# A change to a kernel

A Trainium2 kernel in raw Bass. Each change is traced through the code before it is run; then its result is given, and at the end why.

## The inputs

From the reference program:

~~~python
D_MODEL = 1024
BATCH = 1
SEQ = 256
DEPTH = 2
GRID_W = 64
CTX_LEN = 256
N_MOD = 9
D_FF = 2816
EPS = 1e-6
ROPE_BASE = 10000.0
RET_WIDTH = D_MODEL // 2
RET_HEADS = 4
RET_HEAD_DIM = RET_WIDTH // RET_HEADS
RET_CHUNK = 128
S5_WIDTH = D_MODEL - RET_WIDTH
S5_GROUP = 16
S5_GROUPS = S5_WIDTH // S5_GROUP
S5_STATE = 64
S5_DT_MIN = 0.001
S5_DT_MAX = 0.1
AB_IN_WIDTH = 4 * RET_WIDTH + S5_WIDTH
NA_HEADS = 16
NA_HEAD_DIM = D_MODEL // NA_HEADS
NA_KH_MAX = 8
NA_KW = 16
NA_QBLOCK_W = 16
NA_KSPAN_W = 2 * NA_KW
NEG_INF = -1e30
kernel_name = "hybrid_retention_s5_natten_macaron_dit"
~~~

The reference program's inputs, by name, type and shape:

~~~text
x: float32 [1, 256, 1024]
c: float32 [1, 1024]
ctx: float32 [1, 256, 1024]
c_ctx: float32 [1024]
w_mod: float32 [2, 1024, 9216]
b_mod: float32 [2, 9216]
norm_g: float32 [2, 3, 1024]
ffn_w1: float32 [2, 2, 1024, 5632]
ffn_w2: float32 [2, 2, 2816, 1024]
w_in_ab: float32 [1, 1024, 2560]
w_out_ab: float32 [1, 1024, 1024]
ret_decay_logit: float32 [1, 2, 4]
s5_lam_re: float32 [1, 2, 32, 64]
s5_lam_im: float32 [1, 2, 32, 64]
s5_log_dt: float32 [1, 2, 32]
s5_b_re: float32 [1, 2, 32, 64, 16]
s5_b_im: float32 [1, 2, 32, 64, 16]
s5_c_re: float32 [1, 2, 32, 16, 64]
s5_c_im: float32 [1, 2, 32, 16, 64]
s5_d: float32 [1, 512]
s5_glu_w: float32 [1, 512, 512]
s5_glu_b: float32 [1, 512]
na_w_qkv: float32 [1, 1024, 3072]
na_w_o: float32 [1, 1024, 1024]
na_rpb: float32 [1, 16, 15, 31]
final_g: float32 [1024]
~~~

## The kernel

This version passes the check below. Parts that the changes do not touch are left out, as marked.

~~~python
from contextlib import ExitStack
import numpy as np
import concourse.bass as bass
from concourse import mybir
F32 = mybir.dt.float32
F32R = mybir.dt.float32r
ALU = mybir.AluOpType
ACT = mybir.ActivationFunctionType
AX = mybir.AxisListType
P = 128
D = 1024
KT = D // P
NCTX = 256
NLAT = 256
T = NCTX + NLAT
HALVES = ((0, 0, NCTX), (1, NCTX, T))
FF = 2816
BLOCKS = (12, 10)
N_MOD = 9
GRID_W = 64
NH = 16
# ... lines 22 to 35 left out
BASE, SIZE, ORDER = {}, {}, []
# ... lines 37 to 41 left out
TILES = _n
# ... lines 43 to 53 left out
PIECES = 12
# ... lines 55 to 59 left out
TWO_PI = float(np.nextafter(np.float32(2 * np.pi), np.float32(0)))
# ... lines 61 to 63 left out
C_IDENT, C_SWAP, C_COS, C_SIN, C_STEP, C_WINDOW = 0, 128, 256, 512, 768, 896
C_END = 960
# ... lines 66 to 92 left out
def weight_tiles(x):
    tiles = np.zeros((TILES, P, 2048), np.float32)
# ... lines 95 to 106 left out
    put("glu", column_tiles(x["s5_glu_w"][0], 256))
    put("ab_out", column_tiles(x["w_out_ab"][0], 256))
    qkv = column_tiles(x["na_w_qkv"][0], 256)
    for n, segment in enumerate(("na_q", "na_k", "na_v")):
# ... lines 111 to 113 left out
def laid_out(x):
    out = {"tiles": weight_tiles(x)}
# ... lines 116 to 140 left out
    p, hd, r, c = np.ogrid[0:P, 0:NH, 0:6, 0:GRID_W]
    at = hd * RELH * RELW + (5 - p // GRID_W + r) * RELW - 48 + p % GRID_W + c
    rpb = x["na_rpb"].reshape(-1)
# ... lines 144 to 149 stand in the diff
            return ctx.enter_context(nc.semaphore(name))
        def sbuf(name, shape, dt=F32, scope=ctx):
            return scope.enter_context(nc.sbuf_tensor(name, shape, dt))
        const = sbuf("const", [P, C_END])
# ... lines 154 to 178 left out
        scaled = sbuf("scaled", [P, 2, T])
        normed = sbuf("normed", [P, 2, T])
# ... lines 181 to 189 left out
        with ExitStack() as ffn:
            g_hi = sbuf("g_hi", [P, BLOCKS[0], T], F32R, ffn)
            g_lo = sbuf("g_lo", [P, BLOCKS[0], T], F32R, ffn)
            sil = sbuf("sil", [P, 2, T], F32, ffn)
            gated = sbuf("gated", [P, 2, T], F32, ffn)
# ... lines 195 to 202 left out
            out_t = sbuf("out_t", [P, KT, NLAT], F32, end)
        with ExitStack() as even:
# ... lines 205 to 211 stand in the diff
                wb = sbuf("wb", [P, 4, 2, 4, 32], F32, s5)
                kt = sbuf("kt", [P, 2, 2, P], F32, s5)
                prod = sbuf("prod", [P, 1024], F32, s5)
# ... lines 215 to 226 left out
            with ExitStack() as ret:
                decay = sbuf("decay", [P, 3, 2, 512], F32, ret)
                sig = sbuf("sig", [P, 4, T], F32, ret)
                hstd = sbuf("hstd", [P, 16], F32, ret)
                hrstd = sbuf("hrstd", [P, 16], F32, ret)
# ... lines 232 to 238 stand in the diff
        with ExitStack() as na:
            q_t = sbuf("q_t", [P, KT, NLAT], F32, na)
# ... lines 241 to 246 left out
            bias = sbuf("bias", [P, NH, 6, GRID_W], F32, na)
        const_in, ident_in, columns_in, cond_in = sem("const_in"), sem("ident_in"), sem("columns_in"), sem("cond_in")
        set_done = sem("set_done")
        cond_ready = sem("cond_ready")
        w_in = [sem("w_in0"), sem("w_in1")]
        hi_ready, lo_ready, hi_half = sem("hi_ready"), sem("lo_ready"), sem("hi_half")
        pe_done = sem("pe_done")
        ps_free = [sem("ps_free0"), sem("ps_free1")]
        mod_in = [sem("mod_in0"), sem("mod_in1")]
        h_in = [sem(f"h_in{n}") for n in range(KT // 2)]
        start_in = [sem(f"start_in{n}") for n in range(KT)]
        start_even, start_hi, start_lo = sem("start_even"), sem("start_hi"), sem("start_lo")
        start_product, start_copied, start_turned = sem("start_product"), sem("start_copied"), sem("start_turned")
        start_gain = sem("start_gain")
        mod_summed, mod_ready = sem("mod_summed"), sem("mod_ready")
        sil_ready, g_split = sem("sil_ready"), sem("g_split")
        sq_ready, sq_summed = sem("sq_ready"), sem("sq_summed")
        total_ready, std_ready = sem("total_ready"), sem("std_ready")
        rstd_ready, rstd_spread = sem("rstd_ready"), sem("rstd_spread")
        scaled_ready, a_hi_ready = sem("scaled_ready"), sem("a_hi_ready")
        a_ready, gain_ready = sem("a_ready"), sem("gain_ready")
        half_done, h_half, sq_part, half_summed = sem("half_done"), sem("h_half"), sem("sq_part"), sem("half_summed")
        open_hi, open_lo = sem("open_hi"), sem("open_lo")
        g_hi_ready, normed_lat = sem("g_hi_ready"), sem("normed_lat")
        dve_chain = sem("dve_chain")
        final_ready = sem("final_ready")
        s5_sem = {n: sem("s5_" + n) for n in (
            "rows", "loads", "skip", "act", "tanh", "sin", "b", "pads", "us_act", "wprod", "w", "cprod", "c", "present",
            "ang", "magic", "frac", "abs", "tables", "turned", "vt", "v", "kmm", "k", "rot", "z", "rates", "scan",
            "back", "x", "y", "gelu")}
        ret_sem = {n: sem("ret_" + n) for n in (
            "loads", "gam_in", "qk", "swapped", "rope", "gam", "exp1", "slope", "least", "cross", "exp2", "mask", "s", "p", "o",
            "osq", "kept", "gated", "sum", "std", "rstd", "spread", "mixed", "cast", "mix", "y_split", "ymix")}
        na_sem = {n: sem("na_" + n) for n in (
            "bias", "masked", "s", "added", "max", "exp", "recip", "scaled", "turned", "copied", "o",
            "hi", "mix")}
# ... lines 283 to 288 stand in the diff
        FFN_AT = [slice(t0, T) for t0 in FFN_T0[:3]] + [LAST_AT]
        NORM_T0 = (0, 0, 0, 0, 0, NCTX, NCTX)
        AFTER_NORM = ("ffn0.up0", "s5_in", "ffn1.up0", "ffn2.up0", "na_k", "ffn3.up0")
        def split_halves(segment, n):
            return n - BASE["ffn3.up0"] - 1 if segment.startswith("ffn3") else None
        def width(segment):
            if "down" in segment:
                return BLOCKS[int(segment[-1])] * P
            return 4 * 256 if segment == "glu" else 2048
        def g_base(segment):
            return 22 * int(segment[3]) + (BLOCKS[0] if segment.endswith("1") else 0)
# ... lines 300 to 322 left out
        NORM_BESIDE = {"ffn0.down1": 1, "ab_out": 2, "ffn1.down1": 3, "ffn2.down1": 4, "na_out": 5, "ffn3.down1": 6}
        def norm_first(norm):
            return 0 if norm == 0 else (KT - 1 if "down" in last_h_tile(norm) else KT - 2)
        def last_h_tile(norm):
            return {1: "ffn0.down1", 2: "ab_out", 3: "ffn1.down1", 4: "ffn2.down1", 5: "na_out", 6: "ffn3.down1"}[norm]
        vt = sq[:].rearrange("p s (n j) -> p s n j", n=4)
        rot = scaled[:].rearrange("p n (d r j) -> p n d r j", d=2, r=2)
        back = normed[:].rearrange("p n (d r j) -> p n d r j", d=2, r=2)
        zs = sq_acc[:].rearrange("p (d r j) -> p d r j", d=2, r=2)
        lgam = pt[:, 31, 0:8]
        log_rates = cond_k[:].rearrange("p k v -> p (k v)")
# ... lines 334 to 340 stand in the diff
        xs = stat[:].rearrange("p (n d r x) -> p n d r x", n=2, d=2, r=2)
        block = ctx.enter_context(nc.Block())
# ... lines 343 to 351 left out
        def piece_at(segment, it, slot):
            if segment == "ffn0.up0" and not early(it, 1) and not (isinstance(it, int) and it == 5):
                return 2 * it + slot - 2
            if segment == "ffn0.up1" and early(it, 2):
# ... lines 356 to 372 left out
        def c_products(engine, b, to, x):
            qd = slice(4 * b, 4 * b + 4)
            for n, (p, z) in enumerate(x):
                c = c_in[:, p, qd, :].rearrange("p c (a k) -> p c a k", a=1).broadcast_to([P, 4, 4, 16])
                l = pows[:, z, qd, :].rearrange("p c (n a) -> p c n a", a=1).broadcast_to([P, 4, 4, 16])
                ins = engine.tensor_tensor(to[n].rearrange("p (c n k) -> p c n k", c=4, n=4), c, l, ALU.mult)
# ... lines 379 to 388 left out
            return x[:, b % 2, 2 * ql:2 * ql + 2, :].rearrange("p d (a j) -> p d a j", a=1).broadcast_to([P, 2, 2, P])
        def mixer_loads(sp, segment):
# ... lines 391 to 399 stand in the diff
                sp.wait_ge(ret_sem["ymix"], 4)
                sp.dma_start(cond[:].rearrange("p v c -> p (v c)"), i["cond"]).then_inc(cond_in, 16)
            if segment in BIAS_BESIDE:
                sp.wait_ge(pe_done, BASE["na_k"])
                n = 8 * BIAS_BESIDE.index(segment)
                sp.dma_start(bias[:, n:n + 8].rearrange("p h r c -> p (h r c)"), i["na_bias"][:, n * 384:(n + 8) * 384]
                             ).then_inc(na_sem["bias"], 16)
        @block.sync
        def _(sp):
# ... lines 409 to 419 left out
                src = i["tiles"][bass.ds(n, 1), :, 0:size].rearrange("a p c -> (a p) c")
                sp.dma_start(w_raw[:, slot, 0:size], src).then_inc(w_in[slot], 16)
            def store_piece(p):
                sp.wait_ge(piece_hi, p + 1)
                sp.dma_start(parts[bass.ds(p, 1), 0].rearrange("a p c -> (a p) c"), piece_high.bitcast(F32)).then_inc(piece_stored, 16)
                sp.wait_ge(piece_lo, p + 1)
                sp.dma_start(parts[bass.ds(p, 1), 1].rearrange("a p c -> (a p) c"), piece_low.bitcast(F32)).then_inc(piece_stored, 16)
# ... lines 427 to 437 left out
            def retention_input():
                fetch_weights(BASE["ret_in"] + 1, 2048, 1)
                sp.wait_ge(piece_stored, 32 * PIECES)
# ... lines 441 to 444 left out
                        sp.dma_start(w_raw[:, j - 2, 0:width("glu")], i["tiles"][BASE["glu"] + j - 2, :, 0:width("glu")]
                                     ).then_inc(w_in[j - 2], 16)
            def body(segment, it, last):
                for slot in range(2):
                    n = BASE[segment] + 2 * it + slot
                    if segment == "glu" and slot == 0:
                        continue
                    if early(n, 1):
                        pass
                    elif not (last and slot):
                        fetch_weights(n + 1, width(segment), 1 - slot)
                    elif segment_of(BASE[segment] + SIZE[segment]):
                        fetch_weights(n + 1, width(segment_of(BASE[segment] + SIZE[segment])), 0)
                    fetch_mod(segment, it, slot)
                    p = piece_at(segment, it, slot)
                    if p is not None:
                        if not early(p, 1) and not (isinstance(p, int) and p == 8):
                            store_piece(p - 1)
                        load_piece(p)
                    elif segment == "ffn0.up0" and not early(it, 5) and slot == 0:
# ... lines 465 to 470 stand in the diff
            sp.dma_start(columns[:], i["columns"]).then_inc(columns_in, 16)
# ... lines 472 to 474 left out
            sp.dma_start(const[:, C_IDENT:C_IDENT + P], i["const"][:, C_IDENT:C_IDENT + P]).then_inc(ident_in, 16)
# ... lines 476 to 482 left out
            sp.dma_start(const[:, P:C_END], i["const"][:, P:C_END]).then_inc(const_in, 16)
            sp.dma_start(cond[:].rearrange("p v c -> p (v c)"), i["cond"]).then_inc(cond_in, 16)
            for segment in ORDER:
# ... lines 486 to 491 stand in the diff
                if segment == "ffn0.up0":
                    sp.wait_ge(mod_ready, FIRST_UNITS)
                if segment == "ffn0.down1":
                    sp.wait_ge(mod_ready, 32)
                    sp.dma_start(b_raw[:].rearrange("p n c k -> p (n c k)"), i["s5_b"]).then_inc(s5_sem["loads"], 16)
                    sp.dma_start(c_in[:].rearrange("p n c k -> p (n c k)"), i["s5_c"]).then_inc(s5_sem["loads"], 16)
                peeled = segment in ("ffn0.up0", "ffn0.up1")
                if peeled:
# ... lines 500 to 505 stand in the diff
                if its > 1:
                    body(segment, its - 1, True)
# ... lines 508 to 512 left out
        def _(act):
            passed = [0]
            def split_hi(n, size, slot, count=1, half=None):
# ... lines 516 to 519 left out
                if half is not None:
                    nc.scalar.activation(w_hi[:, slot, 0:b], w_raw[:, slot, 0:b], ACT.Copy).then_inc(hi_half, 1)
                nc.scalar.activation(w_hi[:, slot, b:size], w_raw[:, slot, b:size], ACT.Copy).then_inc(hi_ready, count)
            def piece_to_high(p):
                if p is not None:
# ... lines 525 to 527 left out
                    else:
                        act.wait_ge(piece_stored, 32 * p)
                    nc.scalar.activation(piece_high, piece_raw, ACT.Copy).then_inc(piece_hi, 1)
            def up(segment):
                t0 = FFN_T0[int(segment[3])]
                opens = segment in AFTER_NORM
                def finish(it, slot):
                    act.wait_ge(pe_done, BASE[segment] + 2 * it + slot + 1)
                    nc.scalar.activation(sil[:, slot, t0:T], ps[slot][:, 0, t0:T], ACT.Silu).then_inc(sil_ready, 1)
                    act.wait_ge(ps_free[slot], BASE[segment] // 2 + it + 1)
                    g = g_hi[:, bass.ds(2 * it + slot, 1), FFN_AT[int(segment[3])]].rearrange("p a t -> p (a t)")
                    nc.scalar.activation(g, gated[:, slot, t0:T], ACT.Copy).then_inc(g_hi_ready, 1)
                def body(it, last):
                    for slot in range(2):
                        nxt = width(segment) if not (last and slot) else width(segment_of(BASE[segment] + SIZE[segment]))
                        split_hi(BASE[segment] + 2 * it + slot + 1, nxt, 1 - slot,
                                 half=split_halves(segment, BASE[segment] + 2 * it + slot + 1))
                        finish(it, slot)
                        piece_to_high(piece_at(segment, it, slot))
                if opens:
# ... lines 548 to 550 left out
                    if segment in ("ffn0.up0", "ffn1.up0"):
                        act.wait_ge(cond_in, 16 if segment == "ffn0.up0" else 32)
# ... lines 553 to 572 left out
            def down(segment):
                nxt = segment_of(BASE[segment] + SIZE[segment])
                k_norm = NORM_BESIDE.get(segment)
                tiles = SIZE[segment]
                def step(t, slot, first=False):
                    if segment == "ab_out" and t == 0:
                        pass
                    elif not (isinstance(t, int) and t == tiles - 1):
                        split_hi(BASE[segment] + t + 1, width(segment), 1 - slot, half=split_halves(segment, BASE[segment] + t + 1))
                    elif nxt:
                        split_hi(BASE[segment] + t + 1, width(nxt), 0, half=split_halves(segment, BASE[segment] + t + 1))
                    if k_norm and not first:
                        if "down" in segment:
                            square(k_norm, t - 1, 1 - slot)
# ... lines 587 to 598 stand in the diff
                    with act.Fori(1, tiles // 2 - 1) as it:
                        for slot in range(2):
# ... lines 601 to 608 stand in the diff
            def halved_norm(k_norm):
                n = BASE[AFTER_NORM[k_norm]]
                last = range(norm_first(k_norm), KT)
# ... lines 612 to 620 left out
                def root(half):
                    act.wait_ge(total_ready, PART_BASE[k_norm] + half + 1)
                    nc.scalar.activation(std[:, 2 * half:2 * half + 2], total[:, 2 * half:2 * half + 2], ACT.Sqrt,
                                         bias=eps[:, 0:1]).then_inc(std_ready, 1)
                def high(k, half):
                    b, e = HALVES[half][1:]
                    act.wait_ge(scaled_ready, made(k_norm, k, half))
                    nc.scalar.activation(a_hi[:, k, b:e], ahead[k % 4][:, b:e], ACT.Identity,
                                         bias=modv[:, col(k_norm, 0) + k, half:half + 1]).then_inc(a_hi_ready, 1)
# ... lines 630 to 637 left out
                nc.scalar.activation(w_hi[:, 1, 0:1024], w_raw[:, 1, 0:1024], ACT.Copy).then_inc(open_hi, 1)
# ... lines 639 to 641 left out
                nc.scalar.activation(w_hi[:, 1, 1024:2048], w_raw[:, 1, 1024:2048], ACT.Copy).then_inc(hi_ready, 1)
# ... lines 643 to 645 left out
            def norm(k_norm):
# ... lines 647 to 660 left out
                for k in range(KT):
                    act.wait_ge(scaled_ready, KT * PART_BASE[k_norm] + k + 1)
                    nc.scalar.activation(a_hi[:, k, LAST_AT], ahead[k % 4][:, NCTX:T], ACT.Identity,
                                         bias=modv[:, col(k_norm, 0) + k, 1:2]).then_inc(a_hi_ready, 1)
            def begin():
                def start_rows(m):
# ... lines 667 to 669 left out
                    nc.scalar.activation(start_row[:, m % 2, :], bank[m % 2][:, 0:2 * P], ACT.Copy).then_inc(start_copied, 1)
# ... lines 671 to 675 left out
                for n in range(KT // 2):
# ... lines 677 to 679 left out
                    nc.scalar.activation(scaled[:, n % 2, :], h[:, 2 * n, :], ACT.Square).then_inc(start_even, 1)
                act.wait_ge(total_ready, 1)
                nc.scalar.activation(std[:], total[:], ACT.Sqrt, bias=eps[:, 0:1]).then_inc(std_ready, 1)
                start_rows(0)
                act.wait_ge(w_in[0], 16)
                nc.scalar.activation(w_hi[:, 0, 0:512], w_raw[:, 0, 0:512], ACT.Copy).then_inc(start_hi, 1)
                nc.scalar.activation(w_hi[:, 0, 512:2048], w_raw[:, 0, 512:2048], ACT.Copy).then_inc(hi_ready, 1)
                for k in range(KT):
                    act.wait_ge(scaled_ready, k + 1)
                    act.wait_ge(start_gain, k + 1)
                    for half, b, e in HALVES:
                        ins = nc.scalar.activation(a_hi[:, k, b:e], scaled[:, k % 2, b:e], ACT.Identity,
                                                   bias=modv[:, k, half:half + 1], scale=gain[:, half, k:k + 1])
# ... lines 693 to 695 left out
                    nc.scalar.activation(normed[:, k % 2, NCTX:T], scaled[:, k % 2, NCTX:T], ACT.Identity,
                                         bias=modv[:, k, 1:2], scale=gain[:, 1, k:k + 1]).then_inc(normed_lat, 1)
# ... lines 698 to 700 left out
                    if p is not None:
                        if p == 0:
                            act.wait_ge(w_in[1], 16)
# ... lines 704 to 709 stand in the diff
                    act.wait_ge(S["act"], 1)
                    nc.scalar.activation(q_("t"), q_("r"), ACT.Tanh, scale=0.5).then_inc(S["tanh"], 1)
                if t == 1:
                    act.wait_ge(S["act"], 2)
                    nc.scalar.activation(q_("t"), q_("a"), ACT.Tanh, scale=0.5).then_inc(S["tanh"], 1)
                    nc.scalar.activation(q_("sin"), q_("u"), ACT.Sin, scale=TWO_PI).then_inc(S["sin"], 1)
                    nc.scalar.activation(q_("shalf"), q_("u"), ACT.Sin, scale=TWO_PI / 2).then_inc(S["sin"], 1)
                if t == 2:
                    act.wait_ge(ret_sem["gam"], 1)
                    nc.scalar.activation(lg[1], lg[0], ACT.Exp, scale=-1.0).then_inc(ret_sem["exp1"], 1)
                if t == 3:
                    act.wait_ge(ret_sem["exp1"], 1)
                    nc.scalar.activation(lg[2], lg[1], ACT.Ln, bias=ones[:, 0:1]).then_inc(ret_sem["exp1"], 1)
            def mixer0():
                S, R = s5_sem, ret_sem
# ... lines 725 to 736 left out
                def evacuate(j):
# ... lines 738 to 740 left out
                    if j < 4:
                        nc.scalar.activation(qk[:, 2 * j:2 * j + 2, :], p[:, :, :], ACT.Copy).then_inc(R["qk"], 1)
                    elif j < 6:
                        nc.scalar.activation(vtok[:, :, (j - 4) * 256:(j - 3) * 256],
                                             p.rearrange("p a (b c) -> p (a b) c", b=2), ACT.Copy).then_inc(ps_free[j % 2], 1)
# ... lines 746 to 767 left out
                def scan_rates(pair):
                    if pair >= 2:
                        act.wait_ge(S["scan"], pair - 1)
                    for d in range(2):
                        ins = nc.scalar.activation(rates[:, pair % 2, d, :, 1:P],
                                                   ones[:, 1:P].rearrange("p (a j) -> p a j", a=1).broadcast_to([P, 2, P - 1]), ACT.Copy,
                                                   scale=r4[:, 2 * pair + d:2 * pair + d + 1])
                    ins.then_inc(S["rates"], 1)
                def sines(b):
# ... lines 777 to 780 left out
                    nc.scalar.activation(tcos[:, b % 2], tcos[:, b % 2], ACT.Sin, bias=half_pi[:, 0:1],
                                         scale=-TWO_PI).then_inc(S["tables"], 1)
                def turned(pair):
                    act.wait_ge(S["turned"], pair + 1)
                    nc.scalar.activation(vt[:, pair % 2].rearrange("p a b -> p (a b)"), bank[1 + pair % 2][:],
                                         ACT.Copy).then_inc(S["vt"], 1)
                def kernel_rows(pair):
                    b, ql = pair // 2, pair % 2
                    act.wait_ge(S["kmm"], 2 * b + 2)
                    if pair >= 4:
                        act.wait_ge(S["y"], pair - 3)
                    for s in range(4):
                        at = 32 * (3 - s)
                        ins = nc.scalar.activation(kt[32 * s:32 * s + 32, b % 2, ql, :],
                                                   ps_sum[32 * ql:32 * ql + 32, at:at + P], ACT.Copy)
                    ins.then_inc(S["k"], 1)
                def gelu(pair):
# ... lines 798 to 800 left out
                        ins = nc.scalar.activation(y[32 * q:32 * q + 32, m, t::4],
                                                   bank[0][32 * t:32 * t + 32, q * P:(q + 1) * P], ACT.Gelu_apprx_tanh)
# ... lines 803 to 808 stand in the diff
                sines(0)
# ... lines 810 to 826 stand in the diff
                    nc.scalar.activation(heads[:, hd, :], ps_sum[:], ACT.Copy).then_inc(R["kept"], 1)
                def sigmoids(j):
                    act.wait_ge(pe_done, BASE["glu"] + j + 1)
                    for m in range(2):
                        ins = nc.scalar.activation(sig[:, 2 * j + m, :], glu_to[j][m], ACT.Sigmoid,
                                                   bias=glu_b[:, 2 * j + m:2 * j + m + 1])
                    ins.then_inc(ps_free[j], 1)
# ... lines 834 to 841 stand in the diff
                    if b < 7:
                        angles(b + 1)
# ... lines 844 to 852 stand in the diff
                    if b < 5:
                        evacuate(b + 1)
                    if b < 7:
                        sines(b + 1)
# ... lines 857 to 869 stand in the diff
                keep(1)
                keep(2)
# ... lines 872 to 876 left out
                nc.scalar.activation(hstd[:], bank[1][:, 0:16], ACT.Sqrt, bias=eps[:, 0:1], scale=D / P).then_inc(R["std"], 1)
                for hd in range(4):
                    act.wait_ge(R["mixed"], hd + 1)
                    nc.scalar.activation(a_hi[:, 4 + hd, :], heads[:, hd, :], ACT.Copy).then_inc(R["cast"], 1)
# ... lines 881 to 947 left out
        def _(dve):
# ... lines 949 to 991 left out
            def up(segment):
# ... lines 993 to 1002 left out
                def body(it, last):
                    for slot in range(2):
                        nxt = width(segment) if not (last and slot) else width(segment_of(BASE[segment] + SIZE[segment]))
                        def between():
                            if not early(2 * it + slot, 1):
                                low(2 * it + slot - 1, 1 - slot)
                            split_lo(BASE[segment] + 2 * it + slot + 1, nxt, 1 - slot,
                                     half=split_halves(segment, BASE[segment] + 2 * it + slot + 1))
                        mod_beside(segment, it, slot, between)
                        gating(it, slot)
                        piece_to_low(piece_at(segment, it, slot))
# ... lines 1014 to 1020 left out
                if segment in ("ffn0.up0", "ffn1.up0"):
                    dve.wait_ge(cond_ready, 2 if segment == "ffn0.up0" else 3)
# ... lines 1023 to 1037 left out
            def down(segment):
                f, b = int(segment[3]), int(segment[-1])
                if b == 0:
                    dve.wait_ge(mod_ready, (col(NORM_OF[f], 2) + KT) // 2)
                    for v in range(2):
                        ins = nc.vector.tensor_scalar(gate[:, v, :], modv[:, col(NORM_OF[f], 2):col(NORM_OF[f], 2) + KT, v],
                                                      0.5, None, ALU.mult)
                    link(ins)
                nxt = segment_of(BASE[segment] + SIZE[segment])
                def body(it, last):
                    for slot in range(2):
                        n = BASE[segment] + 2 * it + slot
                        def between():
                            if not (last and slot):
                                split_lo(n + 1, width(segment), 1 - slot, half=split_halves(segment, n + 1))
# ... lines 1053 to 1065 stand in the diff
                    with dve.Fori(0, SIZE[segment] // 2 - 1) as it:
                        body(it, False)
                body(SIZE[segment] // 2 - 1, True)
            def halved_norm(k_norm):
                n = BASE[AFTER_NORM[k_norm]]
                g = (k_norm // 3) * 24 + (k_norm % 3) * KT
                def residual_half(half):
                    b, e = HALVES[half][1:]
                    for k in range(norm_first(k_norm), KT):
                        ins = nc.vector.scalar_tensor_tensor(
                            h[:, k, b:e], closing_to(k_norm, k - norm_first(k_norm), half), gate[:, half, k:k + 1],
                            h[:, k, b:e], ALU.mult, ALU.add)
                    ins.then_inc(h_half if half == 0 else ps_free[1], 1)
                def root_mean_half(half):
# ... lines 1080 to 1084 left out
                    nc.vector.tensor_reduce(total[:, 2 * half:2 * half + 2], parts[:, 2 * half:2 * half + 2], AX.X,
                                            ALU.add).then_inc(total_ready, 1)
                    dve.wait_ge(std_ready, PART_BASE[k_norm] + half + 1)
                    nc.vector.reciprocal(rstd[:, 2 * half:2 * half + 2], std[:, 2 * half:2 * half + 2]).then_inc(rstd_ready, 1)
                def scale(k, half):
# ... lines 1090 to 1092 left out
                    nc.vector.scalar_tensor_tensor(ahead[k % 4][:, b:e], h[:, k, b:e], gain[:, half, k:k + 1],
                                                   bank[half][:, b:e], ALU.mult, ALU.mult).then_inc(scaled_ready, 1)
                def low(k, half):
                    b, e = HALVES[half][1:]
                    dve.wait_ge(a_hi_ready, made(k_norm, k, half))
                    nc.vector.scalar_tensor_tensor(a_lo[:, k, b:e], ahead[k % 4][:, b:e],
                                                   modv[:, col(k_norm, 0) + k, half:half + 1],
                                                   a_hi[:, k, b:e].bitcast(F32), ALU.add, ALU.subtract).then_inc(a_ready, 1)
# ... lines 1101 to 1134 left out
            def norm(k_norm):
# ... lines 1136 to 1147 left out
                def scale(k):
# ... lines 1149 to 1166 left out
            def begin():
                def scale(k):
# ... lines 1169 to 1177 left out
                def parameters(k):
# ... lines 1179 to 1183 left out
                    nc.vector.tensor_scalar(gain[:, :, k], modv[:, KT + k, :], 1.0, gains[:, k:k + 1],
                                            ALU.add, ALU.mult).then_inc(start_gain, 1)
# ... lines 1186 to 1203 left out
                for k in range(KT):
# ... lines 1205 to 1211 left out
                    if k < KT - 2:
                        scale(k + 2)
# ... lines 1214 to 1223 left out
            def root_mean(k_norm):
                t0 = NORM_T0[k_norm]
                dve.wait_ge(sq_summed, KT * (k_norm + 1))
                parts = ps_sum[:, 0:4 * (3 if k_norm else KT // 2)].rearrange("p (n t) -> p t n", t=4)
# ... lines 1228 to 1233 stand in the diff
                def tt(o, a, b, op):
                    link(nc.vector.tensor_tensor(q_(o), q_(a), q_(b), op))
# ... lines 1236 to 1240 left out
                def nearest(o, a):
                    ts(o, a, MAGIC, ALU.add)
# ... lines 1243 to 1264 left out
                if tile == 1:
# ... lines 1266 to 1276 left out
                    dve.wait_ge(ret_sem["gam_in"], 16)
                    link(nc.vector.tensor_scalar(lg[2], lgam, -1.0, None, mul))
                    nc.vector.tensor_tensor(lg[0], lgam, lg[2], ALU.max).then_inc(ret_sem["gam"], 1)
# ... lines 1280 to 1307 left out
                if tile == 4:
                    power(2, 1, 1)
                    power(3, 2, 1)
                    dve.wait_ge(ret_sem["exp1"], 2)
# ... lines 1312 to 1314 left out
                    nc.vector.tensor_scalar(lg[5], lg[3], 256.0, None, mul).then_inc(ret_sem["gam"], 1)
# ... lines 1316 to 1330 left out
                if tile == 6:
                    dve.wait_ge(S["loads"], 32)
# ... lines 1333 to 1337 left out
                if tile == 7:
# ... lines 1339 to 1342 left out
                    nc.vector.tensor_tensor(b_in[:, 1], b4[2], b4[3], add).then_inc(S["b"], 1)
            def mixer0():
# ... lines 1345 to 1350 stand in the diff
                    for q in range(2, 4):
                        for s in range(4):
# ... lines 1353 to 1359 left out
                def build_w(b):
# ... lines 1361 to 1372 left out
                    if b:
                        dve.wait_ge(S["kmm"], 2 * b)
# ... lines 1375 to 1393 left out
                def rotate(pair):
# ... lines 1395 to 1404 left out
                    if pair:
                        dve.wait_ge(S["back"], pair)
                    dve.wait_ge(S["rates"], pair + 1)
                    nc.vector.tensor_tensor_scan(sq_acc[:], rates[:, slot].rearrange("p d r j -> p (d r j)"), scaled[:, 0],
                                                 0.0, mul, add).then_inc(S["scan"], 1)
                def turn_back(pair):
# ... lines 1411 to 1414 left out
                    nc.vector.tensor_tensor(back[:, 1], zs[:, :, ::-1, :], table(tsin, pair), mul).then_inc(S["back"], 1)
                    dve.wait_ge(S["back"], pair + 1)
# ... lines 1417 to 1421 left out
                def rope(j):
                    for m in range(2):
# ... lines 1424 to 1428 left out
                        nc.vector.tensor_tensor(x, x, p, add).then_inc(R["rope"] if m == 0 else ps_free[j % 2], 1)
# ... lines 1430 to 1434 left out
                for b in range(8):
# ... lines 1436 to 1439 left out
                    if b == 6:
                        split_lo(base + 8, width("glu"), 0, 7)
                    rotate(2 * b + 1)
                    turn_back(2 * b + 1)
                    if b < 7:
                        fraction(b + 1)
# ... lines 1446 to 1465 stand in the diff
                    for t in range(2):
# ... lines 1467 to 1471 left out
                def gated_head(hd):
                    dve.wait_ge(R["kept"], hd + 1)
                    nc.vector.tensor_tensor(heads[:, hd, :], heads[:, hd, :], gs[:, hd, :], mul).then_inc(R["gated"], 1)
                def y_mix(j):
                    dve.wait_ge(ps_free[j], (BASE["glu"] + j) // 2 + 1)
                    for m in (2 * j, 2 * j + 1):
# ... lines 1478 to 1484 stand in the diff
                for m in range(4):
                    ins = nc.vector.tensor_copy(a_hi[:, 4 + m, :], y[:, m, :])
                link(ins)
                for m in range(4):
# ... lines 1489 to 1498 stand in the diff
                weigh(3)
# ... lines 1500 to 1507 left out
                dve.wait_ge(pe_done, BASE["glu"] + 2)
                dve.wait_ge(R["gated"], 4)
# ... lines 1510 to 1599 left out
            for k in range(KT):
                nc.vector.scalar_tensor_tensor(out_t[:, k, :], h[:, k, NCTX:T], gains[:, 48 + k:49 + k],
                                               ps_sum[:, NCTX:T], ALU.mult, ALU.mult).then_inc(final_ready, 1)
        @block.gpsimd
        def _(pool):
            def add_squares(k_norm):
                t0 = NORM_T0[k_norm]
                pool.wait_ge(sq_summed, KT * k_norm)
                for k in range(1, KT - 2):
# ... lines 1609 to 1611 left out
                    nc.gpsimd.tensor_tensor(sq_acc[:, t0:T], sq[:, 0, t0:T] if k == 1 else sq_acc[:, t0:T],
                                            sq[:, k % 2, t0:T], ALU.add).then_inc(sq_summed, 2 if k == 1 else 1)
            def mixer0():
                S = s5_sem
                add_squares(1)
                pool.wait_ge(S["b"], 2)
# ... lines 1618 to 1623 stand in the diff
                add_squares(4)
# ... lines 1625 to 1636 left out
        def _(pe):
# ... lines 1638 to 1645 left out
            def up(segment):
                t0 = FFN_T0[int(segment[3])]
                def body(it):
                    for slot in range(2):
                        pe.wait_ge(lo_ready, BASE[segment] + 2 * it + slot + 1)
                        pe.wait_ge(ps_free[slot], BASE[segment] // 2 + it)
                        w = [x[:, slot].rearrange("p (k h f) -> p k h f", k=KT, h=2) for x in (w_hi, w_lo)]
                        for k in range(KT):
                            for m in range(2):
                                mm = three(ps[slot][:, m, t0:T], [x[:, k, m] for x in w],
                                           (a_hi[:, k, FFN_AT[int(segment[3])]], a_lo[:, k, FFN_AT[int(segment[3])]]),
                                           k == 0, k == KT - 1)
                        mm.then_inc(pe_done, 1)
# ... lines 1659 to 2180 left out
~~~

## The check

Each version is built for the chip and then run in the instruction-level simulator with its race detector on. The run must end, and the outputs must be finite and agree with the reference within bounds. A version can fail by a data race, a semaphore race, a deadlock, NaN or inf, wrong values, a read of memory that it has not written, or a refusal by the build. The simulator fills memory that was never written with NaN and refuses most reads of bytes that still belong to an earlier tile.

## Change 1, to the kernel above

~~~diff
--- before.py
+++ after.py
@@ -144,6 +144,7 @@
     out["na_bias"] = rpb[np.clip(at, 0, rpb.size - 1)].reshape(P, NH * 6 * GRID_W)
     return {n: np.ascontiguousarray(a) for n, a in out.items()}
 def program(nc, i, out):
+    masks = nc.dram_tensor("masks", (4, P, 1024), F32, kind="Internal").ap()
     parts = nc.dram_tensor("parts", (PIECES, 2, P, 1024), F32, kind="Internal").ap()
     with ExitStack() as ctx:
         def sem(name):
@@ -205,7 +206,7 @@
             us = sbuf("us", [P, 16, P], F32, even)
             qk = sbuf("qk", [P, 8, T], F32, even)
             vtok = sbuf("vtok", [P, 4, 512], F32, even)
-            lag = sbuf("lag", [P, 512], F32, even)
+            sbuf("even_gap", [P, 512], F32, even)
             with ExitStack() as s5:
                 tcos = sbuf("tcos", [P, 2, 4, P], F32, s5)
                 tsin = sbuf("tsin", [P, 2, 4, P], F32, s5)
@@ -232,7 +233,6 @@
                 sbuf("gap", [P, 5632 - 3072 - 2048 - 32], F32, ret)
                 gs = sbuf("gs", [P, 4, T], F32, ret)
                 scores = sbuf("scores", [P, 4, T], F32, ret)
-                cross = sbuf("cross", [P, 3, 512], F32, ret)
         heads = us[:].rearrange("p (m q) j -> p m (q j)", m=4)
         y = cond[:].rearrange("p v (a j) -> p (v a) j", a=2)
         pt = stat[:, 0:1024].rearrange("p (n c) -> p n c", c=32)
@@ -283,6 +283,8 @@
         out_stored = sem("out_stored")
         piece_in, piece_hi, piece_lo, piece_stored = sem("piece_in"), sem("piece_hi"), sem("piece_lo"), sem("piece_stored")
         parts_in = [sem("parts_in0"), sem("parts_in1")]
+        mask_kept = [sem(f"mask_kept{n}") for n in range(4)]
+        mask_in = [sem(f"mask_in{n}") for n in range(4)]
         NORM_OF = (0, 2, 3, 5)
         FFN_T0 = (0, 0, 0, NCTX)
         LAST_AT = slice(112, 112 + NLAT)
@@ -334,7 +336,8 @@
         lg = [pt[:, 31, 8 * n:8 * n + 8] for n in range(1, 4)] + [log_rates[:, 0:8], log_rates[:, 8:16], columns[:, C_COND:C_COND + 8]]
         prob = [scaled[:, 0], scaled[:, 1], normed[:, 0], normed[:, 1]]
         decay_of = [sq[:]] + [decay[:, n] for n in range(3)]
-        cross_of = [prod[:, 0:512]] + [cross[:, n] for n in range(3)]
+        lag, across = normed[:, 0, :], normed[:, 1, :]
+        mask_of = [sil, gated, scaled, sil]
         ahead = [scaled[:, 0], scaled[:, 1], normed[:, 0], normed[:, 1]]
         hsq = [sq[:, 0], sq[:, 1], normed[:, 0], normed[:, 1]]
         spread_to = [bank[2], bank[0], bank[3], bank[1]]
@@ -391,9 +394,11 @@
             if segment == "ffn0.down0":
                 sp.dma_start(pt[:, 0:3, :].rearrange("p a c -> p (a c)"), i["s5_rows"]).then_inc(s5_sem["rows"], 16)
                 sp.dma_start(lgam, i["decay"]).then_inc(ret_sem["gam_in"], 16)
+            if segment == "ffn0.down1":
+                sp.wait_ge(piece_stored, 32 * PIECES)
+                sp.dma_start(lag, i["lags"]).then_inc(ret_sem["loads"], 16)
             if segment == "ret_in":
                 sp.wait_ge(pe_done, BASE["s5_in"])
-                sp.dma_start(lag[:], i["lags"]).then_inc(ret_sem["loads"], 16)
                 sp.wait_ge(s5_sem["b"], 2)
                 sp.dma_start(skip[:].rearrange("p q c -> p (q c)"), i["s5_skip"]).then_inc(s5_sem["skip"], 16)
             if segment == "ffn1.up0":
@@ -465,6 +470,12 @@
                         store_piece(7)
                     elif segment == "ffn0.up1" and early(it, 3) and slot == 0:
                         store_piece(PIECES - 1)
+            def keep_mask(hd):
+                sp.wait_ge(ret_sem["mask"], hd + 1)
+                sp.dma_start(masks[hd], mask_of[hd][:].rearrange("p n t -> p (n t)")).then_inc(mask_kept[hd], 16)
+            def load_mask(hd):
+                sp.wait_ge(mask_kept[hd], 16)
+                sp.dma_start(decay_of[hd].rearrange("p n t -> p (n t)"), masks[hd]).then_inc(mask_in[hd], 16)
             def fetch_start(m):
                 sp.dma_start(start_w[:, m].rearrange("p k c -> p (k c)"), i["w_start"][m].rearrange("p k c -> p (k c)")
                              ).then_inc(start_in[m], 16)
@@ -486,6 +497,8 @@
                 mixer_loads(sp, segment)
                 if segment == "ret_in":
                     retention_input()
+                    sp.wait_ge(s5_sem["v"], 16)
+                    load_mask(0)
                     continue
                 its = SIZE[segment] // 2
                 body(segment, 0, its == 1)
@@ -500,6 +513,20 @@
                     body(segment, 1, False)
                 if segment == "ffn0.up1":
                     body(segment, 2, False)
+                if segment == "ffn0.down1":
+                    body(segment, 1, False)
+                    keep_mask(0)
+                    body(segment, 2, False)
+                    keep_mask(1)
+                    body(segment, 3, True)
+                    keep_mask(2)
+                    keep_mask(3)
+                    continue
+                if segment == "glu":
+                    sp.wait_ge(s5_sem["back"], 16)
+                    sp.wait_ge(s5_sem["kmm"], 16)
+                    for hd in range(1, 4):
+                        load_mask(hd)
                 if its > 2:
                     with sp.Fori(3 if segment == "ffn0.up1" else 2 if peeled else 1, its - 1) as it:
                         body(segment, it, False)
@@ -587,12 +614,19 @@
                         else:
                             for m in range(2):
                                 square(k_norm, 2 * t - 2 + m, m)
-                if segment == "ffn0.down1":
+                if segment == "ffn0.down0":
+                    for t in range(tiles):
+                        step(t, t % 2, t == 0)
+                        if t % 2:
+                            prepare(t // 2)
+                elif segment == "ffn0.down1":
                     act.wait_ge(piece_stored, 32 * PIECES)
                     for t in range(tiles):
                         step(t, t % 2, t == 0)
-                        if t < tiles - 1:
-                            prepare(t + 1)
+                        if 1 <= t < 5:
+                            exponentials(t - 1)
+                        if t < 4:
+                            slopes(t)
                 elif "down" in segment:
                     step(0, 0, True)
                     step(1, 1)
@@ -601,8 +635,6 @@
                             step(2 * it + slot, slot)
                     step(tiles - 2, 0)
                     step(tiles - 1, 1)
-                    if segment == "ffn0.down0":
-                        prepare(0)
                 else:
                     for t in range(tiles):
                         step(t, t % 2, t == 0)
@@ -704,6 +736,24 @@
                         c = slice(512 * p, 512 * p + 512)
                         nc.scalar.activation(w_hi[:, 1, c], w_raw[:, 1, c], ACT.Copy).then_inc(hi_ready if p == 3 else start_hi, 1)
                 nc.scalar.activation(warm[:], eps[:], ACT.Silu)
+            def slopes(hd):
+                R = ret_sem
+                if hd == 0:
+                    act.wait_ge(g_split, BLOCKS[0] + BLOCKS[1])
+                    act.wait_ge(R["loads"], 16)
+                    act.wait_ge(R["gam"], 2)
+                if hd == 3:
+                    act.wait_ge(mask_kept[0], 16)
+                nc.scalar.activation(mask_of[hd][:, 0, :], lag, ACT.Copy, scale=lg[4][:, 4 + hd:5 + hd]).then_inc(R["slope"], 1)
+            def exponentials(hd):
+                R = ret_sem
+                if hd:
+                    act.wait_ge(R["mask"], hd)
+                nc.scalar.activation(mask_of[hd][:, 1, :], lag, ACT.Exp, bias=lg[5][:, hd:hd + 1], scale=lg[3][:, hd:hd + 1])
+                nc.scalar.activation(across, lag, ACT.Exp, bias=lg[5][:, 4 + hd:5 + hd],
+                                     scale=lg[4][:, 4 + hd:5 + hd]).then_inc(R["cross"], 1)
+                act.wait_ge(R["least"], hd + 1)
+                nc.scalar.activation(mask_of[hd][:, 0, :], mask_of[hd][:, 0, :], ACT.Exp).then_inc(R["exp2"], 1)
             def prepare(t):
                 S = s5_sem
                 if t == 0:
@@ -803,6 +853,7 @@
                     ins.then_inc(S["gelu"], 1)
                 angles(0)
                 present_outputs(0)
+                act.wait_ge(mask_kept[1], 16)
                 scan_rates(0)
                 scan_rates(1)
                 split_hi(base + 1, 2048, 1)
@@ -810,17 +861,6 @@
                 evacuate(0)
                 turned(0)
                 turned(1)
-                def slopes(hd):
-                    act.wait_ge(R["loads"], 16)
-                    act.wait_ge(R["gam"], 2)
-                    act.wait_ge(S["v" if hd == 0 else "y"], 16)
-                    nc.scalar.activation(decay_of[hd][:, 0, :], lag[:], ACT.Copy, scale=lg[4][:, 4 + hd:5 + hd]).then_inc(R["slope"], 1)
-                def exponentials(hd):
-                    nc.scalar.activation(decay_of[hd][:, 1, :], lag[:], ACT.Exp, bias=lg[5][:, hd:hd + 1], scale=lg[3][:, hd:hd + 1])
-                    nc.scalar.activation(cross_of[hd], lag[:], ACT.Exp, bias=lg[5][:, 4 + hd:5 + hd],
-                                         scale=lg[4][:, 4 + hd:5 + hd]).then_inc(R["cross"], 1)
-                    act.wait_ge(R["least"], hd + 1)
-                    nc.scalar.activation(decay_of[hd][:, 0, :], decay_of[hd][:, 0, :], ACT.Exp).then_inc(R["exp2"], 1)
                 def keep(hd):
                     act.wait_ge(R["o"], hd + 1)
                     nc.scalar.activation(hsq[hd], ps_sum[:], ACT.Square).then_inc(R["osq"], 1)
@@ -834,8 +874,9 @@
                 for b in range(8):
                     if b:
                         gelu(2 * b - 1)
-                    kernel_rows(2 * b)
-                    kernel_rows(2 * b + 1)
+                    if b < 7:
+                        kernel_rows(2 * b)
+                        kernel_rows(2 * b + 1)
                     if b >= 6:
                         passed[0] = 48
                         split_hi(base + b + 2, width("glu"), b % 2, 7 if b == 6 else 1)
@@ -844,9 +885,6 @@
                         present_outputs(b + 1)
                         turned(2 * b + 2)
                         turned(2 * b + 3)
-                    if b == 7:
-                        act.wait_ge(S["c"], 8)
-                        slopes(0)
                     if b < 7:
                         scan_rates(2 * b + 2)
                     gelu(2 * b)
@@ -857,13 +895,11 @@
                         scan_rates(2 * b + 3)
                     if b == 6:
                         act.wait_ge(S["c"], 8)
+                        kernel_rows(14)
+                        kernel_rows(15)
                         evacuate(6)
                         evacuate(7)
-                exponentials(0)
                 gelu(15)
-                for hd in range(1, 4):
-                    slopes(hd)
-                    exponentials(hd)
                 keep(0)
                 split_hi(BASE["ab_out"], 2048, 0)
                 sigmoids(0)
@@ -1053,13 +1089,19 @@
                             elif nxt:
                                 split_lo(n + 1, width(nxt), 1 - slot, half=split_halves(segment, n + 1))
                         mod_beside(segment, it, slot, between)
-                        if segment == "ffn0.down1" and 2 * it + slot < KT - 1:
-                            prepare(2 * it + slot + 1)
-                        if segment == "ffn0.down0" and last and slot:
-                            prepare(0)
+                        if segment == "ffn0.down0" and slot:
+                            prepare(it)
+                        if segment == "ffn0.down1":
+                            t = 2 * it + slot
+                            if 2 <= t < 6:
+                                finished(t - 2)
+                            if 1 <= t < 5:
+                                least(t - 1)
+                            if t in (0, 1, 3, 5):
+                                prepare({0: 4, 1: 5, 3: 6, 5: 7}[t])
                         if not (last and slot and closing(segment)):
                             residual(n, slot, 2 * it + slot, 1, FFN_T0[f])
-                if segment == "ffn0.down1":
+                if segment in ("ffn0.down0", "ffn0.down1"):
                     for it in range(SIZE[segment] // 2 - 1):
                         body(it, False)
                 else:
@@ -1228,6 +1270,22 @@
                 nc.vector.tensor_reduce(total[:, t0 // P:], parts[:, t0 // P:], AX.X, ALU.add).then_inc(total_ready, 1)
                 dve.wait_ge(std_ready, PART_BASE[k_norm] + 1)
                 nc.vector.reciprocal(rstd[:, t0 // P:], std[:, t0 // P:]).then_inc(rstd_ready, 1)
+            def least(hd):
+                R = ret_sem
+                dve.wait_ge(R["slope"], hd + 1)
+                d = mask_of[hd]
+                nc.vector.scalar_tensor_tensor(d[:, 0, :], lag, lg[3][:, hd:hd + 1], d[:, 0, :], ALU.mult,
+                                               ALU.min).then_inc(R["least"], 1)
+            def finished(hd):
+                R = ret_sem
+                dve.wait_ge(R["cross"], hd + 1)
+                d = mask_of[hd]
+                nc.vector.tensor_tensor(d[:, 1, :], d[:, 1, :], across, ALU.add)
+                dve.wait_ge(R["exp2"], hd + 1)
+                for t in range(2):
+                    at = d[:, 0, 384 * t:384 * t + P]
+                    ins = nc.vector.tensor_tensor(at, at, const[:, C_IDENT:C_IDENT + P], ALU.add)
+                ins.then_inc(R["mask"], 1)
             def prepare(tile):
                 S = s5_sem
                 mul, add, sub = ALU.mult, ALU.add, ALU.subtract
@@ -1345,6 +1403,8 @@
                 S, R = s5_sem, ret_sem
                 mul, add, sub = ALU.mult, ALU.add, ALU.subtract
                 base = BASE["ret_in"]
+                for hd in range(1, 4):
+                    dve.wait_ge(mask_kept[hd], 16)
                 norm(1)
                 for j in range(2):
                     dve.wait_ge(pe_done, BASE["s5_in"] + j + 1)
@@ -1446,20 +1506,8 @@
                         build_c(b + 1)
                     if b < 4:
                         rope(b)
-                def mask(hd):
-                    dve.wait_ge(R["slope"], hd + 1)
-                    d = decay_of[hd]
-                    nc.vector.scalar_tensor_tensor(d[:, 0, :], lag[:], lg[3][:, hd:hd + 1], d[:, 0, :], mul,
-                                                   ALU.min).then_inc(R["least"], 1)
-                    dve.wait_ge(R["cross"], hd + 1)
-                    nc.vector.tensor_tensor(d[:, 1, :], d[:, 1, :], cross_of[hd], add)
-                    dve.wait_ge(R["exp2"], hd + 1)
-                    for t in range(2):
-                        at = d[:, 0, 384 * t:384 * t + P]
-                        ins = nc.vector.tensor_tensor(at, at, const[:, C_IDENT:C_IDENT + P], add)
-                    ins.then_inc(R["mask"], 1)
                 def weigh(hd):
-                    dve.wait_ge(R["mask"], hd + 1)
+                    dve.wait_ge(mask_in[hd], 16)
                     dve.wait_ge(R["s"], hd + 1)
                     dve.wait_ge(R["o"] if hd else S["y"], hd if hd else 16)
                     d = decay_of[hd].rearrange("p n (t i) -> p n t i", t=2)
@@ -1478,7 +1526,6 @@
                         link(nc.vector.tensor_tensor(y[:, m, :], y[:, m, :], sig[:, m, :], mul))
                         link(nc.vector.tensor_copy(a_hi[:, m, :], y[:, m, :]))
                         nc.vector.tensor_tensor(a_lo[:, m, :], y[:, m, :], a_hi[:, m, :].bitcast(F32), sub).then_inc(R["ymix"], 1)
-                mask(0)
                 weigh(0)
                 dve.wait_ge(S["gelu"], 16)
                 dve.wait_ge(pe_done, BASE["glu"])
@@ -1489,10 +1536,7 @@
                     ins = nc.vector.tensor_tensor(a_lo[:, 4 + m, :], y[:, m, :], a_hi[:, 4 + m, :].bitcast(F32), sub)
                 ins.then_inc(R["y_split"], 1)
                 split_lo(BASE["glu"] + 1, width("glu"), 1)
-                mask(1)
                 weigh(1)
-                mask(2)
-                mask(3)
                 weigh(2)
                 split_lo(BASE["ab_out"], 2048, 0)
                 gated_head(0)
@@ -1618,6 +1662,7 @@
                 nc.gpsimd.memset(cp[:].rearrange("p a b c d e -> p (a b c d e)"), 0.0)
                 nc.gpsimd.memset(stat[:], 0.0)
                 pool.wait_ge(pe_done, BASE["s5_in"])
+                pool.wait_ge(mask_kept[1], 16)
                 nc.gpsimd.memset(rates[:, :, :, :, 0:1], 0.0)
                 nc.gpsimd.memset(wb[:].rearrange("p a b c d -> p (a b c d)"), 0.0).then_inc(S["pads"], 1)
             def mixer1():
~~~

### Trace

1. Hunks in order.
- DRAM `masks` (4, P, 1024) is new.
- `lag` becomes `even_gap` of the same size; `cross` goes.
- Eight semaphores arrive: `mask_kept`, `mask_in`.
- `lag, across` become `normed[:, 0, :]` and `normed[:, 1, :]`; `mask_of = [sil, gated, scaled, sil]`.
- The `lags` DMA moves to `ffn0.down1`, behind `piece_stored`.
- SP gains `keep_mask`, `load_mask`, an unrolled `ffn0.down1`, and mask loads in `ret_in` and `glu`.
- ACT and DVE: `prepare(0..3)` moves into `ffn0.down0`, the mask work into `ffn0.down1`.
- ACT: `mask_kept[1]` before `scan_rates(0)`; `kernel_rows(14)`, `(15)` move into b == 6; the old slopes and exponentials leave.
- DVE: `mask_kept[1..3]` waits open `mixer0`; `weigh` waits on `mask_in`.
- Pool: `mask_kept[1]` before the `rates` memset.

2. Shapes and names. `mask_of[hd][:]` is [P, 2, 512], flattened to [P, 1024], matching `masks[hd]`. `decay_of[hd]` is an AP [P, 2, 512]. `lag` is a [P, 512] slice, used without `[:]`. All compute operands are fp32 SBUF starting at partition 0, legal for ACT and DVE. Printed semaphores come to about 146 with the eight; the Trainium skill gives 256. No space is added: a 2 KiB gap replaces `lag`, and 6 KiB of `cross` goes.

3. Do the masks overlap mixer tensors? If `even` starts where `ffn` does, `g_hi` and `g_lo` take 49152 B, `sil` is 49152–53248, `gated` 53248–57344. In `even`: `us` 8192, `qk` 16384, `vtok` 8192, gap 2048, so `s5` starts at 34816; `tcos` to 38912, `tsin` to 43008, `wb` to 47104, `kt` to 49152, `prod` 49152–53248. So `prod` is `sil`, and the next 4 KiB is `gated`. The ret gap constant 5632 floats equals 4608 plus 1024, consistent with `rates` sitting there. DVE, the writer of products, waits for `mask_kept[1..3]` first; mask 0 is covered because `slopes(3)` waited `mask_kept[0]`. ACT and Pool wait `mask_kept[1]` before `rates`. `scaled` is held by `mask_kept[2]` before `norm(1)`. Closed on the printed layout.

4. Are the mask buffers free at the start? `slopes(0)` waits `g_split` 22, so all reads of `sil` and `gated` by gating and splitting are over. `normed[:, 0]` is loaded after `piece_stored` 384, and ACT waits the same before touching `across` or `scaled`. The last `store_piece(11)` is issued in `ffn0.up1`, before the wait on SP, so SP does not block itself.

5. Does the down1 handshake cycle? DVE t=0 runs `prepare(4)`, raising `gam` to 2; it needs `exp1` 2, from ACT `prepare(2)` and `(3)` at down0 t=5 and t=7. ACT t=0 then runs `slopes(0)`. t=1: DVE `least(0)` meets slope 1; ACT `exponentials(0)` meets least 1, then `slopes(1)`. t=2: DVE `finished(0)` gives mask 1; ACT `exponentials(1)` waits mask 1 before overwriting `across`. t=3: DVE `finished(1)`, `least(2)`; ACT `exponentials(2)`, then `slopes(3)` waits `mask_kept[0]`. t=4: DVE `finished(2)`, `least(3)`; ACT `exponentials(3)` with mask 3. t=5: `finished(3)` gives mask 4. ACT `square` of tile t-1 needs a residual from DVE trip t-1, whose own waits are on ACT trip t-1 or earlier, or on the same trip ahead of any ACT wait on it. No cycle.

6. Does SP starve that chain? `body(0)` and `body(1)` fetch tiles up to 4 before `keep_mask(0)` waits mask 1, made at DVE t=2, which needs tile 3 only. ACT t=3 needs tile 4, already fetched. `body(2)` fetches 5 and 6; `keep_mask(1)` waits mask 2 from DVE t=3. `body(3)` fetches 7 and the next segment; `keep_mask(2)` and `(3)` wait masks 3 and 4. The `continue` skips no tile, because `body(3, True)` is the last of its four pairs.

7. Is `mask` a full completion? `finished` adds to `d[:, 1]` without an increment, and the later identity add carries it. The Trainium skill states that the VectorE queue is strict FIFO and that a held or drained next op starts after the previous; the increment sits on the last engine instruction of that queue. `d[:, 0]` comes from ACT behind `exp2`. `masks` is read back only after `mask_kept` 16; each semaphore has one DMA, as the skill asks for in-flight DMAs.

8. The reloads. Mask 0 goes into `sq`, aliased by `vt`, after `v` 16, the wait the removed `slopes(0)` also held; `v` being the consumer of `vt` lies in omitted PE lines. `decay` spans 3072 floats: `tcos`, `tsin`, `wb` exactly. `build_w` waits `kmm` 2b before rewriting `wb`, so `kmm` 16 marks its last printed read. The last table read, `table(tsin, pair)`, carries `back`, 16 at the end, with the earlier DVE read ahead of it. `kt` and `prod` lie past the loaded range. `weigh` reads after `mask_in`, and `hsq` overwrites `sq` only after `o`, which follows `weigh`.

9. `kernel_rows(14)`, `(15)` at b == 6 wait `kmm` 16 and `y` 11, 12. `y` 12 needs pair 11 only. The eighth C build is already awaited there by `c` 8, and `scan_rates(15)` and `gelu(12)` are issued ahead of it on ACT. `y` of pair 14 itself needs `k`. Kernel banks `kt[:, 1]` were last read by pairs 10 and 11. Closed, with PE's order omitted.

10. `prepare(0..3)` in down0: eight tiles, odd t gives 0..3 on both engines, in the same order. `gam_in` and `rows` are loaded at down0. ACT's printed writes there are `q_` columns and `lg[1]`, `lg[2]` in `pt`. `log_rates` in `cond_k` is written by `prepare(4)`, still in down1. Scratch of `prepare(2..3)` and `b4` of `prepare(6..7)` is in omitted lines; whether it meets modulation buffers, `scaled` or `sil` cannot be settled.

11. SP in `ret_in` now waits `v` 16 before the `ab_out` fetch; both `glu` tiles are issued beforehand by `retention_input`, so nothing printed before `v` 16 needs a later SP load. The `glu` waits on `back` and `kmm` follow the `ab_out` fetch. No cycle.

12. Weighing: no printed line gives a fault. The riskiest new access is the mask in `sil` and `gated` beneath `prod` and `rates`, closed by `dve.wait_ge(mask_kept[hd], 16)` and the two `mask_kept[1]` waits. The residue is omitted scratch in `prepare`. The forecast is a pass.

Verdict before the run: it passes the check (chance of passing: 70 in 100).

### Result

The version passed the check. It also gave the right result on a Trainium2 chip.

## Why change 1 passed

A near version failed with a data race:

~~~text
RaceCondition: Single-core race (core 0)
WRITE(scaled) without proper synchronization with prior op READ(scaled) that updates mask_kept2 to 16, but this WRITE only waited on mask_kept2 >= 0. The prior op is SDMA packets on HWDGE queue of SP (qSPDynamicHW) engines 0,1,2,3,4,5,6,7,8,9,10,11,12,13,14,15 (#122 on engine 0).
Prior Instruction I-329 :  SP DMACopy wait:S[ret_mask]>=3 out=[dt.float32@masks_set+262144:[[1024, 128], [1, 1024]]] in=[dt.float32@scaled_set:[[1024, 128], [1, 1024]]] queue=qSPDynamicHW mode=Copy oob_is_err=True cce_op=AluOpType.bypass single_packet=False ant_dge_precooked=True  update:S[mask_kept2]+=16
[cut]
~~~

From that version to this one:

~~~diff
--- before.py
+++ after.py
@@ -854,4 +854,5 @@
                 angles(0)
                 present_outputs(0)
+                act.wait_ge(mask_kept[1], 16)
                 scan_rates(0)
                 scan_rates(1)
@@ -1403,4 +1404,6 @@
                 mul, add, sub = ALU.mult, ALU.add, ALU.subtract
                 base = BASE["ret_in"]
+                for hd in range(1, 4):
+                    dve.wait_ge(mask_kept[hd], 16)
                 norm(1)
                 for j in range(2):
@@ -1660,4 +1663,5 @@
                 nc.gpsimd.memset(stat[:], 0.0)
                 pool.wait_ge(pe_done, BASE["s5_in"])
+                pool.wait_ge(mask_kept[1], 16)
                 nc.gpsimd.memset(rates[:, :, :, :, 0:1], 0.0)
                 nc.gpsimd.memset(wb[:].rearrange("p a b c d -> p (a b c d)"), 0.0).then_inc(S["pads"], 1)
~~~

The weakest place is the reuse of `scaled`. `mask_of = [sil, gated, scaled, sil]` parks mask 2 there, and `keep_mask(2)` copies it to DRAM while DVE can go on into `mixer0`. There `norm(1)` likely writes `scaled` again through `ahead` (its `scale` lines are left out).

DVE's own `ret_sem["mask"]` increment only lets the DMA start. The message shows what is missing: the later write did not wait for the semaphore that the DMA raises after its read. The Trainium skill agrees that only the full 16 shows that a DMA is finished.

In this version `dve.wait_ge(mask_kept[hd], 16)` for hd 1 to 3 stands before `norm(1)`. Mask 0 needs no wait of its own there: `slopes(3)` follows `act.wait_ge(mask_kept[0], 16)`, and mask 3 comes after it.

The near version lacks that loop. Its message names I-329, which waits `ret_mask` >= 3, reads `scaled` and writes `masks` at offset 262144, that is 2 × 128 × 1024, so mask 2. The WRITE waited only on `mask_kept2 >= 0`. The writing instruction is not named; likely it is a DVE write of `norm(1)`. SP's own wait in `load_mask` does not hold DVE at `norm(1)`.

The trace in hindsight. The forecast was right. Step 3 decided it: it named `scaled` "held by `mask_kept[2]` before `norm(1)`", which is the wait whose absence the near version's message reports. No step that the forecast rests on is found false; step 1 is loose, since `prepare(0)` already stood in `ffn0.down0` and only `prepare(1..3)` moves there from `ffn0.down1`.

Recounted and holding: 146 semaphores, `prod` at 49152–53248 on `sil`, `decay` at 3072 floats, `g_split` 22, `piece_stored` 384, `kmm` 16, and `y` 11 and 12.

Step 3 rested on left-out layout lines, steps 8, 9 and 11 on left-out PE or SP lines, and step 10 left `prepare` scratch open. The pass settles these for the checker. Step 7 leaned on FIFO and drain, though the skill says the drain is no data-visibility fence; the right result on the chip shows no harm there, and no more.

To carry over. When a change stores a reused SBUF buffer to DRAM by DMA, check that the next write of that buffer is ordered after the DMA's completion, for example by a wait for its completion semaphore on the writing engine or on an engine that the writer has since waited for; the semaphore that started the DMA, or a wait on the issuing queue alone, does not order a write by another engine.
